# A change to a kernel

A Trainium2 kernel in raw Bass. Each change is traced through the code before it is run; then its result is given, and at the end why.

## The inputs

From the reference program:

~~~python
D_MODEL = 1024
BATCH = 1
SEQ = 256
DEPTH = 2
HEAD_DIM = 64
GROUP_HEADS = 4
GROUP_WIDTH = GROUP_HEADS * HEAD_DIM
N_GROUPS = 4
MIX_WIDTH = N_GROUPS * GROUP_WIDTH
ROPE_THETA = 10000.0
EPS = 1e-6
Q_BLOCK = 128
NEG = -1e30
MLA_Q_RANK = 192
MLA_KV_RANK = 128
MLA_NOPE = 64
MLA_ROPE = 32
MLA_V = 64
MLA_QK = MLA_NOPE + MLA_ROPE
SWA_KV_HEADS = 2
WINDOW = 128
MOBA_BLOCK = 256
MOBA_TOPK = 3
D_FF = 2816
CONV_WIDTH = 3
PLE_DIM = 256
SB_COLS = 3 * GROUP_WIDTH
MLA_COLS = MLA_Q_RANK + MLA_KV_RANK + MLA_ROPE
SWA_COLS = GROUP_WIDTH + 2 * SWA_KV_HEADS * HEAD_DIM
MOBA_COLS = 3 * GROUP_WIDTH
OFF_SB = 0
OFF_MLA = OFF_SB + SB_COLS
OFF_SWA = OFF_MLA + MLA_COLS
OFF_MOBA = OFF_SWA + SWA_COLS
N_IN = OFF_MOBA + MOBA_COLS
kernel_name = 'hybrid_parallel_head_groups_block'
_drawn_inputs = setup_inputs
def setup_inputs(seed: int = 0) -> dict:
    key = jax.random.key(seed)
    ks = jax.random.split(key, 32)
    f32 = jnp.float32
    def nrm(k, shape, fan_in):
        return jax.random.normal(k, shape, f32) * (fan_in ** -0.5)
    def gain(k, shape):
        return 1.0 + 0.05 * jax.random.normal(k, shape, f32)
    L = DEPTH
    return {
        'x': jax.random.normal(ks[0], (BATCH, SEQ, D_MODEL), f32),
        'p': jax.random.normal(ks[1], (DEPTH, BATCH, SEQ, PLE_DIM), f32),
        'positions': jnp.tile(jnp.arange(SEQ, dtype=jnp.int32)[None, :], (BATCH, 1)),
        'attn_norm': gain(ks[2], (L, D_MODEL)),
        'w_in': nrm(ks[3], (L, D_MODEL, N_IN), D_MODEL),
        'mla_q_norm': gain(ks[4], (L, MLA_Q_RANK)),
        'mla_w_uq': nrm(ks[5], (L, MLA_Q_RANK, GROUP_HEADS * MLA_QK), MLA_Q_RANK),
        'mla_kv_norm': gain(ks[6], (L, MLA_KV_RANK)),
        'mla_w_ukv': nrm(ks[7], (L, MLA_KV_RANK, GROUP_HEADS * (MLA_NOPE + MLA_V)), MLA_KV_RANK),
        'mla_q_gain': gain(ks[8], (L, MLA_QK)),
        'mla_k_gain': gain(ks[9], (L, MLA_QK)),
        'swa_q_gain': gain(ks[10], (L, HEAD_DIM)),
        'swa_k_gain': gain(ks[11], (L, HEAD_DIM)),
        'swa_sinks': 0.5 * jax.random.normal(ks[12], (L, GROUP_HEADS), f32),
        'moba_q_gain': gain(ks[13], (L, HEAD_DIM)),
        'moba_k_gain': gain(ks[14], (L, HEAD_DIM)),
        'group_norm': gain(ks[15], (L, MIX_WIDTH)),
        'w_o': nrm(ks[16], (L, MIX_WIDTH, D_MODEL), MIX_WIDTH * 2 * DEPTH),
        'ffn_norm': gain(ks[17], (L, D_MODEL)),
        'w_up': nrm(ks[18], (L, D_MODEL, 2 * D_FF), D_MODEL),
        'conv_w': nrm(ks[19], (L, CONV_WIDTH, 2 * D_FF), CONV_WIDTH),
        'conv_b': 0.01 * jax.random.normal(ks[20], (L, 2 * D_FF), f32),
        'w_down': nrm(ks[21], (L, D_FF, D_MODEL), D_FF * 2 * DEPTH),
        'ple_proj': nrm(ks[22], (L, PLE_DIM, D_MODEL), PLE_DIM * 2 * DEPTH),
        'ple_gate': nrm(ks[23], (L, D_MODEL, D_MODEL), D_MODEL),
    }
def setup_inputs(seed=0):
    import zlib
    import numpy as np
    out = dict(_drawn_inputs(seed))
    spreads = {}
    factors = {'mla_q_norm': 4.667,
     'mla_q_gain': 4.278,
     'mla_k_gain': 4.526,
     'swa_q_gain': 4.066,
     'swa_k_gain': 4.485,
     'swa_sinks': 64.0,
     'moba_q_gain': 4.8,
     'moba_k_gain': 4.567,
     'conv_b': 8.0}
    for name, (base, spread) in spreads.items():
        noise = np.random.default_rng([zlib.crc32(name.encode()), seed]).standard_normal(out[name].shape)
        drawn = base * np.exp(spread * noise) if base else spread * noise
        out[name] = __import__('jax').numpy.asarray(drawn.astype(out[name].dtype))
    for name, factor in factors.items():
        out[name] = (out[name] * factor).astype(out[name].dtype)
    return out
~~~

## The kernel

This version passes the check below. Parts that the changes do not touch are left out, as marked.

~~~python
from contextlib import ExitStack
import numpy as np
import concourse.bass as bass
from concourse import mybir
F32 = mybir.dt.float32
F32R = mybir.dt.float32r
BF16 = mybir.dt.bfloat16
I32 = mybir.dt.int32
ALU = mybir.AluOpType
ACT = mybir.ActivationFunctionType
AX = mybir.AxisListType
P = 128
D = 1024
SEQ = 256
DEPTH = 2
TT = SEQ // P
KT = D // P
H = 4
HD = 64
# ... lines 20 to 23 left out
QR, KVR = 192, 128
NOPE, PE_DIM = 64, 32
QK = NOPE + PE_DIM
DFF = 2816
FT = DFF // P
PLE = 256
# ... lines 30 to 32 left out
MLA_COLS = QR + KVR + PE_DIM
# ... lines 34 to 37 left out
S_MLAQ, S_MLAK = 256, 256 + QK
# ... lines 39 to 42 left out
S_ROW = -(-S_ALL // 16) * 16
RING = 3
# ... lines 45 to 77 left out
MAGIC = 1.5 * 2.0 ** 23
TWO_PI = [6.28125, 0.0019353071693331003, 1.0253691153482577e-11]
# ... lines 80 to 88 left out
ST_X = _cols(8)
ST_L = _cols(8)
# ... lines 91 to 100 left out
ST_G = _cols(16)
# ... lines 102 to 135 left out
def build(nc, x_in, p_cols, positions, w_in, w_uq, w_ukv, attn_cols, norm_gains,
          small_gains, w_o, w_up, conv_cols, w_down, ple_proj, ple_gate, out):
    with ExitStack() as ctx:
        def sb(name, shape, dt=F32):
            return ctx.enter_context(nc.sbuf_tensor(name, shape, dt))
        def sem(name):
            return ctx.enter_context(nc.semaphore(name))
        with nc.sbuf_tensor("raw", [P, DEEP, SLOT], F32) as raw:
# ... lines 144 to 146 left out
        rope_c = sb("rope_c", [P, TT, HD])
        ident_b = sb("ident_b", [P, P], BF16)
        inv_freq = sb("inv_freq", [P, HD // 2])
        wh1 = sb("wh1", [P, SLOT + UP_AT], F32R)
        rope_s = sb("rope_s", [P, TT, HD])
# ... lines 152 to 166 left out
        rope_c32 = sb("rope_c32", [P, TT, PE_DIM])
        rope_s32 = sb("rope_s32", [P, TT, PE_DIM])
        kpe = sb("kpe", [P, TT, PE_DIM])
# ... lines 170 to 184 left out
        rot = sb("rot", [P, TT, 512])
        uq_h = sb("uq_h", [P, 2, H * QK], F32R)
        tmp = sb("tmp", [P, 1024])
        with nc.sbuf_tensor("pT_l", [P, 2, SEQ], F32R) as pT_l:
            pass
        pT = sb("pT", [P, 2, SEQ])
# ... lines 191 to 204 left out
        pr = sb("pr", [P, 2, TT, 512])
# ... lines 206 to 215 left out
        neg_ones = sb("neg_ones", [P, P])
        neg_tri_r = sb("neg_tri_r", [P, P], F32R)
        neg_ones_r = sb("neg_ones_r", [P, P], F32R)
        sg = sb("sg", [P, S_ROW])
        conv = sb("conv", [P, 4, 2 * FT])
        pos_i = sb("pos_i", [P, TT], I32)
        pos_f = sb("pos_f", [P, TT])
        st = sb("st", [P, ST_ALL])
        ps = ctx.enter_context(nc.psum_tensor("ps", [P, 8, 512], F32))
        mk = hT[:].rearrange("p k n -> p (k n)")[:, 0:TT * H * QK].rearrange(
            "p (t h n) -> p t h n", t=TT, h=H)
        mq = lat[:, 0:768].rearrange("p (t h n) -> p t h n", t=TT, h=H)
        mkv = pr[:, 0].rearrange("p t (h n) -> p t h n", h=H)
        pp = [pr[:, t, half] for t in range(TT) for half in range(2)]
# ... lines 230 to 260 left out
        tmp2 = tmp[:].rearrange("p (t n) -> p t n", t=TT)
        raw_landed = [sem(f"raw_landed{n}") for n in range(DEEP)]
        h_made = sem("h_made")
        l_made = sem("l_made")
        ffn_l_made = sem("ffn_l_made")
        w_used = sem("w_used")
        x_landed = [sem(f"x_landed{t}") for t in range(TT)]
        pos_landed = sem("pos_landed")
        gcol_landed = sem("gcol_landed")
# ... lines 270 to 276 stand in the diff
        block = ctx.enter_context(nc.Block())
        def load_small(eng, layer):
            eng.dma_start(sg[:, 0:S_ALL], small_gains[layer].partition_broadcast(P)
                          ).then_inc(F["sg_landed"], 16)
            eng.dma_start(uq[:, 0, :], w_uq[layer][0:P, :]).then_inc(F["uq_landed"], 16)
            for rows in (slice(0, QR - P), slice(QR - P, P)):
                eng.dma_start(uq[rows, 1, :], w_uq[layer][P:QR, :]).then_inc(F["uq2_landed"], 16)
# ... lines 284 to 289 left out
        def stat(a, n=1):
            return st[:, a:a + n]
        def per_head(ap, width):
            return ap.unsqueeze(2).broadcast_to([P, ap.shape[1], width])
# ... lines 294 to 298 left out
        def lows(layer, u):
            return layer * LOWS[U_POOL] + LOWS[u + 1]
# ... lines 301 to 343 left out
        def _(pool):
            for t, v in ((neg_half, -0.5), (ident, 0.0), (causal, 0.0), (above, 0.0),
                         (neg_tri, -1.0), (neg_ones, -1.0)):
                pool.memset(t[:], v).then_inc(consts_made, 1)
            for j in range(HD // 2):
                freq = float(np.float32(ROPE_THETA ** (-2.0 * j / HD)))
                last = pool.memset(inv_freq[:, j:j + 1], freq)
            last.then_inc(consts_made, 1)
            pool.wait_ge(consts_made, 7)
            for t, op, fill, sign in ((ident, ALU.not_equal, 1.0, 1), (causal, ALU.is_ge, NEG, 1),
                                      (above, ALU.is_gt, NEG, -1), (neg_tri, ALU.is_ge, 0.0, 1)):
                pool.affine_select(out=t[:], in_=t[:], compare_op=op, fill=fill, base=0,
                                   pattern=[[-sign, P]], channel_multiplier=sign
                                   ).then_inc(consts_made, 1)
            pool.wait_ge(consts_made, 8)
            pool.tensor_copy(ident_b[:], ident[:]).then_inc(consts_made, 1)
            pool.wait_ge(consts_made, 12)
            steps = [0]
            def chained(ins):
                steps[0] += 1
                ins.then_inc(pool_step, 1)
                pool.wait_ge(pool_step, steps[0])
            def mean(a, n, width):
                return pool.tensor_scalar(stat(a, n), stat(a, n), 1.0 / width, EPS, ALU.mult,
                                          ALU.add)
            def inverse_root(a, n):
                return pool.tensor_tensor(stat(a + n, n), stat(a, n), neg_half[:, 0:n], ALU.pow)
            for layer in range(DEPTH):
                base = before(layer)
                def low(u, done=ffn_l_made):
                    slot, n = u % DEEP, COLS[u]
                    pool.wait_ge(h_made, highs(layer, u))
                    pool.tensor_tensor(wl[:, slot, 0:n], raw[:, slot, 0:n],
                                       w_high(u)[:, 0:n].bitcast(F32), ALU.subtract
                                       ).then_inc(done, 1)
                def x_root(n, t):
                    if n:
                        pool.wait_ge(F["mean_ready"], base["mean_ready"] + t + 1)
                    else:
                        pool.wait_ge(F["x_squared"], base["x_squared"] + 2 * t + 2)
                        chained(pool.tensor_tensor(stat(ST_X + 4 + t), stat(ST_X + 2 * t),
                                                   stat(ST_X + 2 * t + 1), ALU.add))
                        chained(mean(ST_X + 4 + t, 1, 1))
                    pool.tensor_tensor(stat(ST_X + 6 + t), stat(ST_X + 4 + t), neg_half[:, 0:1],
                                       ALU.pow).then_inc(F["roots"], 1)
                def group_root(n):
                    pool.wait_ge(F["group_sq"], base["group_sq"] + TT * (n + 1))
                    chained(mean(ST_G + 4 * n, TT, GW))
                    inverse_root(ST_G + 4 * n, TT).then_inc(F["roots"], 1)
                def query_scale(rs, r, width):
                    pool.tensor_scalar(stat(rs, 8).rearrange("p (t h) -> p t h", t=TT), r,
                                       width ** -0.5, 0.0, ALU.mult, ALU.add
                                       ).then_inc(F["roots"], 1)
                def heads_root(a, kh, rs, n, group=None):
                    m = TT * (H + kh)
                    pool.wait_ge(F["sums_ready"], base["sums_ready"] + n)
                    chained(mean(a, m, HD))
                    sums, r = (stat(o, m).rearrange("p (t h) -> p t h", t=TT) for o in (a, a + m))
# ... lines 402 to 406 left out
                    power(slice(H, H + kh)).then_inc(F["roots"], 1)
                    if group is not None:
                        group_root(group)
                    chained(power(slice(0, H)))
                    query_scale(rs, r[:, :, 0:H], HD)
                if layer == 0:
                    for z in (qk_sb, qk_moba, qk_swa):
                        pool.memset(z[:, 0:H, :], 0.0).then_inc(consts_made, 1)
# ... lines 415 to 420 stand in the diff
                            return sg[:, a:a + n].unsqueeze(1).broadcast_to([P, TT, n])
                        for o, table, g in (
                                (gc[:, i], rope_c[:], gain(c, HD)),
                                (gs[:, i, :, 0:32], rope_s[:, :, 0:32], gain(c + 32, 32)),
                                (gs[:, i, :, 32:64], rope_s[:, :, 32:64], gain(c, 32))):
                            last = pool.tensor_tensor(o, table, g, ALU.mult)
                    last.then_inc(F["tables"], 1)
                pool.wait_ge(F["sums_ready"], base["sums_ready"] + 1)
                mean(ST_L, 2, QR)
# ... lines 430 to 438 stand in the diff
                                           .broadcast_to([P, TT, H]), ALU.add))
                chained(mean(ST_M, 16, QK))
                pool.tensor_tensor(stat(ST_M + 24, 8), stat(ST_M + 8, 8), neg_half[:, 0:8],
                                   ALU.pow).then_inc(F["roots"], 1)
# ... lines 443 to 448 stand in the diff
                for n in range(1, 4):
                    group_root(n)
                for t in range(TT):
                    x_root(1, t)
                pool.wait_ge(F["hn_ready"], base["hn_ready"] + 4)
                for u in (*range(U_POOL, U_DOWN + DVE_FROM), *range(U_GATE, UNITS)):
                    if u == U_GATE:
                        pool.wait_ge(F["sevens_added"], base["sevens_added"] + 1)
                    low(u)
                if layer + 1 < DEPTH:
                    pool.wait_ge(F["sg_landed"], 16 * (layer + 2))
                    make_tables()
        @block.scalar
        def _(act):
            act.dma_start(gcol[:], attn_cols).then_inc(gcol_landed, 16)
            def x_square(i):
                t, c = quarter(i)
                return act.activation(hn[:, t, c], x[:, t, c], ACT.Square, scale=D ** -0.5,
                                      accum_out=stat(ST_X + i))
            for layer in range(DEPTH):
                base = before(layer)
                def high(u, halves=None):
                    slot, n, c = u % DEEP, COLS[u], 0
                    act.wait_ge(raw_landed[slot],
                                (layer * (UNITS // DEEP) + u // DEEP + 1) * 16)
                    last = u - RING
                    while last in WHOLE:
                        last -= RING
                    act.wait_ge(w_used, layer * UNITS + last + 1 + RING)
                    if halves:
                        c = n // 2
                        act.activation(w_high(u)[:, 0:c], raw[:, slot, 0:c], ACT.Copy
                                       ).then_inc(F[halves], 1)
                    act.activation(w_high(u)[:, c:n], raw[:, slot, c:n], ACT.Copy
                                   ).then_inc(h_made, 1)
# ... lines 484 to 495 left out
                def latent_high(a, unit, layer, name):
                    n = COLS[unit]
                    act.wait_ge(raw_landed[unit], (layer * (UNITS // DEEP) + 1) * 16)
                    act.activation(a[:, 0:n], raw[:, unit, 0:n], ACT.Copy).then_inc(F[name], 1)
                def copied(dst, src, ready, n, done, **kw):
                    if ready == "unit":
# ... lines 502 to 505 left out
                def rooted(dst, src, t, name, n, done):
                    if name == "unit":
                        unit_done(act, layer, n)
                    else:
                        act.wait_ge(F[name], base[name] + n)
                    act.activation(dst, src, ACT.Identity, scale=stat(ST_X + 6 + t)
                                   ).then_inc(F[done], 1)
                def exps(g, rs, den, order=PAIRED, parts=range(PARTS)):
# ... lines 514 to 517 left out
                    for part in parts:
                        act.wait_ge(F["softmax_bias"], base["softmax_bias"] + PARTS * g + part + 1)
                        cols = range(ST_ALL)[part_heads(order, part)]
                        w = PART_COLS[part]
                        w = (w.stop - w.start) // len(cols)
                        for i, col in enumerate(cols):
                            c = PART_COLS[part].start + i * w
                            act.activation(pb[:, c:c + w],
                                           ps[:, PART_BANKS[part], i * w:(i + 1) * w], ACT.Exp,
                                           bias=stat(NB + col), scale=stat(rs + col),
                                           accum_out=stat(den + col)
# ... lines 529 to 533 left out
                def group_squares(n):
# ... lines 535 to 539 left out
                    for t in range(TT):
                        src = hn[:, t, c:c + GW] if n else ps[:, 3, t * GW:(t + 1) * GW]
                        act.activation(junk(t), src, ACT.Square,
                                       accum_out=stat(ST_G + 4 * n + t)
# ... lines 544 to 556 left out
                else:
                    for t in range(TT):
                        act.wait_ge(x_landed[t], 16)
                        for half in range(2):
                            x_square(2 * t + half).then_inc(F["x_squared"], 1)
                    act.dma_start(pos_i[:], positions).then_inc(pos_landed, 16)
                    x_high(0, AT_START)
                    latent_high(pt_r, M_MLA_B, 0, "mla_high")
                high(M_SB_Q, halves="sbq_high")
                if layer == 0:
# ... lines 567 to 588 stand in the diff
                for o, w in ((uq_h, uq), (ukv_h, ukv)):
                    act.activation(o[:], w[:], ACT.Copy).then_inc(F["up_high"], 1)
                high(4)
                for t in range(TT):
                    copied(cT_h[:, :, t * P:(t + 1) * P],
                           ps[:, 4 + t, 0:384].rearrange("p (k n) -> p k n", k=3),
                           "lat_T", 1 + t, "cT_ready")
                high(5)
                act.dma_start(ng[:], norm_gains[layer, D:3 * D].partition_broadcast(P)
                              ).then_inc(F["ng_landed"], 16)
                for t in range(TT):
                    copied(mq[:, t].rearrange("p h n -> p (h n)"), ps[:, 4 + 2 * t, 0:H * QK],
                           "mla_up", 1 + t, "mla_up_ready")
                    copied(pr[:, 0, t, :], ps[:, 5 + 2 * t, :], "lat_T", 2, "mla_up_ready")
                act.wait_ge(F["mla_up_ready"], base["mla_up_ready"] + 4)
                act.wait_ge(F["sums_ready"], base["sums_ready"] + 1)
                act.activation(rot[:, :, 0:H * QK], mq.rearrange("p t h n -> p t (h n)"),
                               ACT.Square).then_inc(F["squared"], 1)
                for t in range(TT):
                    act.activation(
                        tmp[:, t * 256:(t + 1) * 256].rearrange("p (h n) -> p h n", h=H),
                        mkv[:, t, :, 0:NOPE], ACT.Square).then_inc(F["squared"], 1)
                for t in range(TT):
                    rooted(v_sb[:, t, :], ps[:, t, 0:256], t, "unit", M_SB_V, "v_ready")
# ... lines 613 to 628 left out
                for t in range(TT):
                    rooted(pr[:, 1, t, :], ps[:, 2 + t, :], t, "unit", M_MOBA_B, "pr_ready")
                act.wait_ge(F["pr_ready"], base["pr_ready"] + 4)
                act.wait_ge(F["sums_ready"], base["sums_ready"] + 2)
                act.activation(rot[:], pr[:, 1], ACT.Square).then_inc(F["squared"], 1)
                def mT_out(t):
                    for a in range(2):
                        copied(mT[0:QK, a, :, t * P:(t + 1) * P],
                               ps[0:QK, a, :].rearrange("p (k n) -> p k n", k=H),
# ... lines 638 to 652 left out
                for t in range(TT):
                    rooted(pr[:, 1, t, 0:384], ps[:, SWA_BANKS[t], 0:384], t, "unit", M_SWA_B,
                           "pr_ready")
                    act.activation(v_swa[:, t, :], ps[:, SWA_BANKS[t], 384:512], ACT.Identity,
                                   scale=stat(ST_X + 6 + t)).then_inc(F["v_ready"], 1)
                act.wait_ge(F["pr_ready"], base["pr_ready"] + 6)
                act.activation(tmp2[:, :, 0:384], pr[:, 1, :, 0:384], ACT.Square
                               ).then_inc(F["squared"], 1)
# ... lines 661 to 686 left out
                act.wait_ge(F["p_landed"], base["p_landed"] + 16)
                act.activation(pT_h[:], pT[:], ACT.Copy).then_inc(F["proj_high"], 1)
# ... lines 689 to 696 left out
                act.activation(stat(SNK, 8), stat(SNK, 8), ACT.Exp).then_inc(F["sink_exp"], 1)
# ... lines 698 to 721 left out
                def taps(s, half):
                    par, bank = s % 2, 4 * (1 - s % 2) + 2 * half
                    act.wait_ge(F["halves_summed"], base["halves_summed"] + 2 * s + half + 1)
                    for j in range(2):
                        f = s * 2 + half * FT + j
                        act.activation(cv[par][:, 2 * half + j, :], ps[:, bank + j, 0:SEQ],
                                       ACT.Identity, bias=conv[:, 3, f:f + 1],
                                       scale=conv[:, 2, f:f + 1]).then_inc(F["tap2"], 1)
# ... lines 730 to 752 left out
                act.wait_ge(F["conv_landed"], base["conv_landed"] + 16)
# ... lines 754 to 799 left out
        def _(pe):
            pe.sem_inc(w_used, RING)
            pe.wait_ge(consts_made, 6)
# ... lines 803 to 805 left out
            pe.wait_ge(consts_made, 12)
            for layer in range(DEPTH):
                base = before(layer)
                def unit(u):
# ... lines 810 to 814 left out
                    elif u < U_POOL:
                        pe.wait_ge(l_made, lows(layer, u))
# ... lines 817 to 1036 left out
                pe.wait_ge(F["roots_wide"], base["roots_wide"] + 1)
# ... lines 1038 to 1049 left out
                if layer == 0:
                    pe.wait_ge(consts_made, 15)
# ... lines 1052 to 1065 left out
                pe.wait_ge(F["pr_ready"], base["pr_ready"] + 2)
# ... lines 1067 to 1105 left out
                pe.wait_ge(F["pr_ready"], base["pr_ready"] + 3)
# ... lines 1107 to 1129 left out
                pe.wait_ge(F["pr_ready"], base["pr_ready"] + 4)
# ... lines 1131 to 1167 left out
                def project_last():
# ... lines 1169 to 1183 left out
                    pe.wait_ge(l_made, lows(layer, u))
# ... lines 1185 to 1197 left out
                pe.wait_ge(F["pr_ready"], base["pr_ready"] + 6)
# ... lines 1199 to 1348 left out
                slot, high = unit(U_GATE)
# ... lines 1350 to 1369 left out
                def gate(n, t, half):
                    (k0, m), (slot, high), b = GATE_ROWS[n], unit(U_GATE + n), 2 * t + half
# ... lines 1372 to 1385 left out
                        mm = gate(n, 1, half)
                        if half == 1:
                            mm.then_inc(w_used, 1)
                        if half == 1 and n == 2 and layer + 1 < DEPTH:
                            x_T(x, AT_START, ("x_done", 0), quarters=(0, 1))
                    if half == 0:
                        mm.then_inc(F["gate_ready"], 1)
# ... lines 1393 to 1437 stand in the diff
                dve.wait_ge(F["xT_ready"], base["xT_ready"] + k + 1)
                c = slice(4 * half, 4 * half + 4)
                tt(hT[:, c, t * P:(t + 1) * P],
                   ps[:, AT_START[k], :].rearrange("p (k n) -> p k n", k=4),
                   gcol[:, layer, c].unsqueeze(2).broadcast_to([P, 4, P]), ALU.mult
                   ).then_inc(F["hT_ready"], 1)
            for layer in range(DEPTH):
                base = before(layer)
                def x_mean(t):
                    dve.wait_ge(F["x_squared"], base["x_squared"] + 4 + 2 * t + 2)
                    stt(stat(ST_X + 4 + t), stat(ST_X + 2 * t), EPS, stat(ST_X + 2 * t + 1),
                        ALU.add, ALU.add).then_inc(F["mean_ready"], 1)
                def norm(n):
                    for i in range(4):
# ... lines 1452 to 1454 left out
                        dve.wait_ge(F["roots"], base["roots"] + 13 * n + t + 1)
                        g = ng[:, G_FFN + c.start:G_FFN + c.stop]
                        stt(hn[:, t, c], x[:, t, c], stat(ST_X + 6 + t), g, ALU.mult, ALU.mult
                            ).then_inc(F["hn_ready"], 1)
                def x_low(n, banks, quarters=range(4)):
                    for k in quarters:
# ... lines 1461 to 1466 left out
                        tt(l[o], src, h[o].bitcast(F32), ALU.subtract
                           ).then_inc(F["xT_low"], 1)
                def latent_low(o, a, unit, n, high, low):
                    dve.wait_ge(F[high], n)
                    c = slice(0, COLS[unit])
                    tt(o[:, c], raw[:, unit, c], a[:, c].bitcast(F32), ALU.subtract
                       ).then_inc(F[low], 1)
                def rotate(i, c, n):
# ... lines 1475 to 1477 left out
                    src, r, o = view(pr[:, 1]), view(rot), view(tmp2)
                    last = tt(r, src, gc[:, i].unsqueeze(2).broadcast_to([P, TT, n, HD]), ALU.mult)
                    for a in range(2):
                        last = tt(o[:, :, :, a * w:(a + 1) * w],
                                  src[:, :, :, (1 - a) * w:(2 - a) * w],
                                  gs[:, i, :, a * w:(a + 1) * w].unsqueeze(2)
                                  .broadcast_to([P, TT, n, w]), ALU.mult)
                    return last
                def rotated(kh, name):
                    if kh == H:
                        tt(rot[:], rot[:], tmp2, ALU.add).then_inc(F[name], 1)
                        return
                    for t in range(TT):
                        order = [ap[:, t, 0:GW].rearrange("p (a b n) -> p b a n", a=2, b=2)
                                 for ap in (rot, tmp2)]
                        tt(pr[:, 1, t, 0:GW].rearrange("p (b a n) -> p b a n", a=2, b=2),
# ... lines 1494 to 1497 left out
                def low(u, halves=False):
                    slot, n, c = u % DEEP, COLS[u], 0
                    if halves:
                        c = n // 2
                        dve.wait_ge(F["sbq_high"], base["sbq_high"] + 1)
                        tt(wl[:, slot, 0:c], raw[:, slot, 0:c], w_high(u)[:, 0:c].bitcast(F32),
                           ALU.subtract).then_inc(F["sbq_low"], 1)
                    dve.wait_ge(h_made, highs(layer, u))
                    tt(wl[:, slot, c:n], raw[:, slot, c:n], w_high(u)[:, c:n].bitcast(F32),
                       ALU.subtract).then_inc(l_made, 1)
                def split_unit(u):
# ... lines 1509 to 1514 left out
                    tt(wl[:, slot, 0:n], raw[:, slot, 0:n], high.bitcast(F32), ALU.subtract
                       ).then_inc(l_made, 1)
                def low_part(u, part):
# ... lines 1518 to 1523 left out
                    last = tt(wl[:, slot, c], raw[:, slot, c], w_high(u)[:, c].bitcast(F32),
                              ALU.subtract)
                    if part:
                        last.then_inc(l_made, 1)
                def group_low(n):
                    g = GROUP_ORDER[n]
                    dve.wait_ge(F["mix_ready"], base["mix_ready"] + n + 1)
                    tt(mixed(False, g), ps[:, 7, :].rearrange("p (k n) -> p k n", k=2),
                       mixed(True, g).bitcast(F32), ALU.subtract).then_inc(F["mix_low"], 1)
                def sums_made(ins, k):
                    ins.then_inc(F["sums_ready"], 1)
# ... lines 1535 to 1540 left out
                def keys_scaled(a, kh, root):
                    dve.wait_ge(F["roots"], base["roots"] + root)
# ... lines 1543 to 1547 left out
                def row_max(g, rs, order=PAIRED, sinks=None):
                    if g:
                        dve.wait_ge(F["probs_ready"], base["probs_ready"] + 8 * g)
                    for part in range(PARTS):
                        heads = part_heads(order, part)
# ... lines 1553 to 1555 left out
                        dve.wait_ge(F["scores_ready"], base["scores_ready"] + PARTS * g + part + 1)
                        chained(dve.tensor_reduce(
                            col(MX), ps[:, PART_BANKS[part], :].rearrange("p (h n) -> p h n", h=n),
                            AX.X, ALU.max))
                        if sinks is None:
                            stt(col(NB), col(MX), -1.0, col(rs), ALU.mult, ALU.mult
# ... lines 1562 to 1564 left out
                        sink = sg[:, sinks + h0:sinks + h0 + n]
                        chained(tt(col(MX), col(MX), col(rs), ALU.mult))
                        chained(tt(col(MX), col(MX), sink, ALU.max))
                        ts(col(NB), col(MX), -1.0, None, ALU.mult
                           ).then_inc(F["softmax_bias"], 1)
                        tt(col(SNK), sink, col(MX), ALU.subtract).then_inc(F["sink_arg"], 1)
                def probs_out(g):
                    dve.wait_ge(F["pv_ready"], base["pv_ready"] + g + 1)
                    for part in range(2 if g else PARTS):
                        dve.wait_ge(F["probs_T"], base["probs_T"] + PARTS * g + part + 1)
                        dve.tensor_copy(pt[:, PART_COLS[part]], ps[:, PART_BANKS[part], :]
# ... lines 1576 to 1585 left out
                def divided(n, bank, den):
                    chained(dve.reciprocal(stat(RDEN, 8), stat(den, 8)))
                    dve.wait_ge(F["o_T"], base["o_T"] + n + 1)
                    tt(out_heads(n), ps[:, bank, :].rearrange("p (t h n) -> p t h n", t=TT, h=H),
                       stat(RDEN, 8).rearrange("p (t h) -> p t h", t=TT).unsqueeze(3)
                       .broadcast_to([P, TT, H, HD]), ALU.mult).then_inc(F["group_out"], 1)
                def group_norm(n):
                    dve.wait_ge(F["roots"], base["roots"] + (10 + n if n else 9))
                    c = GROUP_ORDER[n] * GW
                    for t in range(TT):
                        o, g = hn[:, t, c:c + GW], ng[:, G_GROUP + c:G_GROUP + c + GW]
                        src = o if n else ps[:, 3, t * GW:(t + 1) * GW]
                        last = stt(o, src, stat(ST_G + 4 * n + 2 + t), g, ALU.mult, ALU.mult)
                    last.then_inc(F["group_done"], 1)
                if layer == 0:
                    dve.wait_ge(gcol_landed, 16)
                    for k in range(4):
                        turned(layer, k)
                    x_low(0, AT_START)
                    latent_low(wl[:, M_MLA_B], pt_r, M_MLA_B, 1, "mla_high", "mla_low")
                else:
                    x_low(0, AT_START, (0, 1))
# ... lines 1608 to 1623 stand in the diff
                for a, c, w in ((ST_L, 0, QR), (ST_L + 2, QR, KVR), (ST_PE, QR + KVR, PE_DIM)):
                    last = dve.tensor_reduce(stat(a, 2), rot[:, :, c:c + w], AX.X, ALU.add)
                sums_made(last, 1)
                def rope32(o, src, scratch, shape):
                    full, half = [*shape, PE_DIM], [*shape, 16]
                    def table(a, c, w):
                        a = a[:, :, c:c + w]
                        return a if len(shape) == 2 else a.unsqueeze(2).broadcast_to([*shape, w])
                    one, two = scratch
                    tt(one, src, table(rope_c32, 0, PE_DIM), ALU.mult)
                    at = [slice(None)] * (len(shape))
                    for a in range(2):
                        last = tt(two[(*at, slice(a * 16, a * 16 + 16))],
                                  src[(*at, slice(16 - a * 16, 32 - a * 16))],
                                  table(rope_s32, a * 16, 16), ALU.mult)
                    chained(last)
                    return tt(o, one, two, ALU.add)
                kp = tmp[:, 512:576].rearrange("p (t n) -> p t n", t=TT)
# ... lines 1642 to 1649 stand in the diff
                        v = pr[:, 0, t, c:c + w]
                        stt(v, v, stat(ST_L + 4 + 2 * j + t), sg[:, g:g + w], ALU.mult, ALU.mult)
                    o = pr[:, 0, t, LAT_TWICE:LAT_TWICE + P].rearrange("p (a n) -> p a n", a=2)
                    v, g = (a.unsqueeze(1).broadcast_to([P, 2, QR - P]) for a in (
                        pr[:, 0, t, P:QR], sg[:, S_QN + P:S_QN + QR]))
                    last = stt(o, v, stat(ST_L + 4 + t), g, ALU.mult, ALU.mult)
                    last.then_inc(F["lat_done"], 1)
                dve.wait_ge(F["row_root"], base["row_root"] + 1)
                dve.tensor_copy(rrow[:], ps[:, 7, 256:512]).then_inc(F["rrow_ready"], 1)
                dve.wait_ge(F["up_high"], base["up_high"] + 2)
                for o, w, h in ((uq_l, uq, uq_h), (ukv_l, ukv, ukv_h)):
                    tt(o[:], w[:], h[:].bitcast(F32), ALU.subtract).then_inc(F["up_low"], 1)
                for t in range(TT):
                    dve.wait_ge(F["cT_ready"], base["cT_ready"] + t + 1)
                    tok = slice(t * P, (t + 1) * P)
                    src = ps[:, 4 + t, 0:384].rearrange("p (k n) -> p k n", k=3)
                    tt(cT_l[:, 0:3:2, tok], src[:, 0:3:2], cT_h[:, 0:3:2, tok].bitcast(F32),
                       ALU.subtract)
                    o = cT_h[QR - P:P, 1, tok]
                    tt(o, src[QR - P:P, 1], o.bitcast(F32), ALU.subtract).then_inc(F["cT_low"], 1)
                def sb_rooted(rows, heads, bank, scale):
                    c = ps[rows, bank, :].rearrange("p (k n) -> p k n", k=2)
# ... lines 1672 to 1677 stand in the diff
                dve.wait_ge(F["rrow_ready"], base["rrow_ready"] + 1)
                unit_done(dve, layer, M_SB_Q)
                for rows, heads in EVEN_ODD:
                    sb_rooted(rows, heads, 2, HD ** -0.5)
                unit_done(dve, layer, M_SB_K)
                sb_rooted(slice(0, P), slice(H, H + 2), 3, 1.0)
                low(5)
                dve.wait_ge(F["squared"], base["squared"] + 5)
                dve.tensor_reduce(stat(ST_M, 8),
                                  rot[:, :, 0:H * QK].rearrange("p t (h n) -> p t h n", n=QK),
                                  AX.X, ALU.add)
                sums_made(dve.tensor_reduce(
                    stat(ST_M + 8, 8), tmp[:, 0:512].rearrange("p (h n) -> p h n", n=NOPE),
                    AX.X, ALU.add), 2)
                q8 = mq.rearrange("p t h n -> p (t h) n")
                chained(tt(q8, q8, sg[:, S_MLAQ:S_MLAQ + QK].unsqueeze(1)
                           .broadcast_to([P, 8, QK]), ALU.mult))
                qpe = mq[:, :, :, NOPE:QK]
                rope32(qpe, qpe, [tmp[:, 512 + 256 * a:768 + 256 * a].rearrange(
                    "p (t h n) -> p t h n", t=TT, h=H) for a in range(2)], [P, TT, H]
                    ).then_inc(F["mla_qk"], 1)
                dve.wait_ge(F["roots"], base["roots"] + 4)
                rk = stat(ST_M + 24, 8).rearrange("p (t h) -> p t h", t=TT)
                chained(tt(mk[:, :, :, 0:NOPE], mkv[:, :, :, 0:NOPE],
                           rk.unsqueeze(3).broadcast_to([P, TT, H, NOPE]), ALU.mult))
                k8 = mk[:].rearrange("p t h n -> p (t h) n")[:, :, 0:NOPE]
                tt(k8, k8, sg[:, S_MLAK:S_MLAK + NOPE].unsqueeze(1).broadcast_to([P, 8, NOPE]),
                   ALU.mult)
                tt(mk[:, :, :, NOPE:QK], kpe[:].unsqueeze(2).broadcast_to([P, TT, H, PE_DIM]),
                   rk.unsqueeze(3).broadcast_to([P, TT, H, PE_DIM]), ALU.mult
# ... lines 1708 to 1710 left out
                split_unit(M_SWA_B)
                for b in range(3):
                    c = slice(b * 512, (b + 1) * 512)
                    dve.wait_ge(F["sb_log"], base["sb_log"] + b + 1)
                    stt(sb_sp[:, c], ps[:, 4 + b, :], 0.0, sb_e[:, c], ALU.max, ALU.add
                        ).then_inc(F["sb_soft"], 1)
                for b in range(3):
                    c = slice(b * 512, (b + 1) * 512)
                    dve.wait_ge(F["sp_high"], base["sp_high"] + b + 1)
                    tt(pt_r[:, c], sb_sp[:, c], sp_h[b].bitcast(F32), ALU.subtract
                       ).then_inc(F["sp_low"], 1)
                dve.wait_ge(F["squared"], base["squared"] + 6)
                head_sums(ST_B, H, rot, 3)
# ... lines 1724 to 1727 left out
                chained(rotate(3, GW, H))
                rotated(H, "moba_qk")
                out_copied(0, 3)
                dve.wait_ge(F["squared"], base["squared"] + 7)
# ... lines 1732 to 1753 left out
                tt(wl[:, U_PROJ % DEEP, :], raw[:, U_PROJ % DEEP, :], proj_h[:].bitcast(F32),
                   ALU.subtract).then_inc(F["proj_low"], 1)
# ... lines 1756 to 1765 left out
                def add_to_x(name, unit, done, quarters=range(4)):
                    for b in quarters:
# ... lines 1768 to 1772 left out
                        tt(x[:, t, c], x[:, t, c], ps[:, b, :], ALU.add).then_inc(F[done], 1)
                low_part(U_FFN, 0)
                add_to_x("wo_done", U_PROJ - 1, "x_mid", (0, 1))
                tt(pT_l[:], pT[:], pT_h[:].bitcast(F32), ALU.subtract).then_inc(F["proj_low"], 1)
# ... lines 1777 to 1783 left out
                def summed(s, half):
# ... lines 1785 to 1787 left out
                    tt(o, o, low_halves[half], ALU.add).then_inc(F["halves_summed"], 1)
                    dve.wait_ge(F["halves_summed"], base["halves_summed"] + 2 * s + half + 1)
                def taps(s, half):
                    par, bank = s % 2, 4 * (1 - s % 2) + 2 * half
                    for tap, name, before in ((1, "tap1", "tap2"), (0, "conv_done", "tap1")):
                        d = 2 - tap
                        for j in range(2):
# ... lines 1795 to 1798 left out
                            stt(o, ps[:, bank + j, 0:SEQ - d], conv[:, tap, f:f + 1], o,
                                ALU.mult, ALU.add).then_inc(F[name], 1)
                def product(s):
# ... lines 1802 to 1805 left out
                    tt(o, g, cv[s % 2][:, 2:4, :], ALU.mult).then_inc(F["prod"], 1)
# ... lines 1807 to 1810 left out
                dve.wait_ge(F["conv_landed"], base["conv_landed"] + 16)
# ... lines 1812 to 1820 left out
                def weight_sums(i):
# ... lines 1822 to 1829 left out
                    tt(t3, b12, b22, ALU.add).then_inc(F["w_sums"], 1)
                    for n, (o, one, two) in enumerate(((b12, b12, b11), (t2, b12, b22),
                                                       (t4, t2, b21))):
                        tt(o, one, two, ALU.add).then_inc(F["w_sums"], 1)
                        if n < 2:
                            dve.wait_ge(F["w_sums"], base["w_sums"] + 4 * i + n + 2)
                def act_sums(i):
# ... lines 1837 to 1844 left out
                    tt(s4, a12, s2, ALU.add).then_inc(F["a_sums"], 1)
# ... lines 1846 to 1881 left out
                tt(parts[0], parts[0], minus_both, ALU.add).then_inc(F["sevens_added"], 1)
# ... lines 1883 to 1888 left out
                for b in range(4):
# ... lines 1890 to 1894 left out
                    tt(x[:, t, c], x[:, t, c], hn[:, t, c], ALU.add).then_inc(F["x_done"], 1)
# ... lines 1896 to 1898 left out
def kernel(x, p, positions, attn_norm, w_in, mla_q_norm, mla_w_uq, mla_kv_norm, mla_w_ukv,
# ... lines 1900 to 1911 left out
    conv_cols = np.concatenate([taps, bias], axis=2)
    p_cols = a["p"][:, 0].transpose(0, 2, 1).reshape(DEPTH, PLE // P, P, SEQ).transpose(0, 2, 1, 3)
# ... lines 1914 to 1926 left out
~~~

## The check

Each version is built for the chip and then run in the instruction-level simulator with its race detector on. The run must end, and the outputs must be finite and agree with the reference within bounds. A version can fail by a data race, a semaphore race, a deadlock, NaN or inf, wrong values, a read of memory that it has not written, or a refusal by the build. The simulator fills memory that was never written with NaN and refuses most reads of bytes that still belong to an earlier tile. The race detector takes semaphore waits and drains, with what follows from them, as order. Queue order serves between TensorE's matmuls and transposes, except in the row-tile case below; on another engine it does not order a compute instruction's write after an earlier compute instruction's read, whatever the distance. It also counts as data races, when nothing orders them, two engines on one PSUM bank and 32-partition quadrant, reads included; two matmuls from different row tiles of one tiling mode into one bank and quadrant; and two Pool instructions in which different Q7 cores both read or both write the same 16 partitions, the cores being counted from each operand's start partition. A wait on an engine's compute instruction covers its earlier compute instructions. Most reads of SBUF or PSUM bytes last written under another tensor's name are refused, padding included.

## Change 1, to the kernel above

~~~diff
--- before.py
+++ after.py
@@ -270,7 +270,7 @@
         out_landed = sem("out_landed")
         consts_made = sem("consts_made")
         signs_made = sem("signs_made")
-        rope_step, rope_arg, rope_sin = sem("rope_step"), sem("rope_arg"), sem("rope_sin")
+        rope_arg, rope_sin = sem("rope_arg"), sem("rope_sin")
         rope_done = sem("rope_done")
         dve_step, pool_step = sem("dve_step"), sem("pool_step")
         F = {name: sem(name) for name in PER_LAYER}
@@ -415,6 +415,39 @@
                     pool.wait_ge(consts_made, 15)
                 for t in range(TT):
                     x_root(0, t)
+                def rope_angles():
+                    ts, tt = pool.tensor_scalar, pool.tensor_tensor
+                    angle, turns, part = tmp[:, 128:192], tmp[:, 192:256], tmp[:, 256:320]
+                    pool.wait_ge(pos_landed, 16)
+                    chained(pool.tensor_copy(pos_f[:], pos_i[:]))
+                    for t in range(TT):
+                        chained(ts(angle[:, t * 32:(t + 1) * 32], inv_freq[:], pos_f[:, t:t + 1],
+                                   None, ALU.mult))
+                    chained(ts(turns, angle, float(1.0 / (2.0 * np.pi)), MAGIC, ALU.mult,
+                               ALU.add))
+                    chained(ts(turns, turns, -MAGIC, None, ALU.add))
+                    for length in TWO_PI:
+                        chained(ts(part, turns, length, None, ALU.mult))
+                        chained(tt(angle, angle, part, ALU.subtract))
+                    pi = 3.1415925
+                    chained(ts(tmp[:, 0:64], angle, pi, -pi, ALU.min, ALU.max))
+                    chained(ts(part, tmp[:, 0:64], 0.0, 2.0, ALU.max, ALU.mult))
+                    chained(tt(part, tmp[:, 0:64], part, ALU.subtract))
+                    ts(tmp[:, 64:128], part, float(np.pi / 2), None, ALU.add
+                       ).then_inc(rope_arg, 1)
+                def rope_tables():
+                    pool.wait_ge(rope_sin, 2)
+                    pool.tensor_copy(rope_c[:, :, 32:64], rope_c[:, :, 0:32])
+                    chained(pool.tensor_scalar(rope_s[:, :, 0:32], rope_s[:, :, 32:64], -1.0, None,
+                                               ALU.mult))
+                    for a in range(2):
+                        pool.tensor_copy(rope_c32[:, :, a * 16:(a + 1) * 16],
+                                         rope_c[:, :, 0:32:2])
+                        last = pool.tensor_copy(rope_s32[:, :, a * 16:(a + 1) * 16],
+                                                rope_s[:, :, a * 32:(a + 1) * 32:2])
+                    last.then_inc(rope_done, 1)
+                if layer == 0:
+                    rope_angles()
                 def make_tables():
                     for i, c in enumerate((S_SWAQ, S_SWAK, S_MOBAQ, S_MOBAK)):
                         def gain(a, n):
@@ -430,9 +463,7 @@
                 chained(mean(ST_L + 2, 2, KVR))
                 inverse_root(ST_L, 4).then_inc(F["roots"], 1)
                 if layer == 0:
-                    pool.wait_ge(F["sg_landed"], base["sg_landed"] + 16)
-                    pool.wait_ge(rope_done, 1)
-                    make_tables()
+                    rope_tables()
                 pool.wait_ge(F["sums_ready"], base["sums_ready"] + 2)
                 ssk = stat(ST_M + 8, 8).rearrange("p (t h) -> p t h", t=TT)
                 chained(pool.tensor_tensor(ssk, ssk, stat(ST_PE, 2).unsqueeze(2)
@@ -443,6 +474,11 @@
                 chained(pool.tensor_tensor(stat(ST_M + 16, 8), stat(ST_M, 8), neg_half[:, 0:8],
                                            ALU.pow))
                 query_scale(RS_MLA, stat(ST_M + 16, 8).rearrange("p (t h) -> p t h", t=TT), QK)
+                if layer == 0:
+                    pool.wait_ge(l_made, lows(layer, M_SWA_B))
+                    pool.wait_ge(F["sg_landed"], base["sg_landed"] + 16)
+                    pool.wait_ge(rope_done, 1)
+                    make_tables()
                 heads_root(ST_B, H, RS_MOBA, 3)
                 low(U_WO, F["out_low"])
                 heads_root(ST_S, 2, RS_SWA, 4, group=0)
@@ -567,22 +603,22 @@
                     act.wait_ge(consts_made, 12)
                     for o, t in ((neg_tri_r, neg_tri), (neg_ones_r, neg_ones)):
                         act.activation(o[:], t[:], ACT.Copy).then_inc(signs_made, 1)
+                act.dma_start(pT[:], p_cols[layer]).then_inc(F["p_landed"], 16)
+                act.dma_start(conv[:], conv_cols[layer]).then_inc(F["conv_landed"], 16)
+                high(3)
+                act.wait_ge(F["roots"], base["roots"] + 2)
+                for t in range(TT):
+                    rooted(pr[:, 0, t, 0:MLA_COLS], ps[:, t, 0:MLA_COLS], t, "unit", M_MLA_B,
+                           "pr_ready")
+                for t in range(TT):
+                    act.wait_ge(F["pr_ready"], base["pr_ready"] + t + 1)
+                    act.activation(rot[:, t, 0:MLA_COLS], pr[:, 0, t, 0:MLA_COLS], ACT.Square
+                                   ).then_inc(F["squared"], 1)
                 if layer == 0:
                     act.wait_ge(rope_arg, 1)
                     for table, a in ((rope_s[:, :, 32:64], 0), (rope_c[:, :, 0:32], 64)):
                         act.activation(table, tmp[:, a:a + 64].rearrange("p (t n) -> p t n", t=TT),
                                        ACT.Sin).then_inc(rope_sin, 1)
-                act.dma_start(pT[:], p_cols[layer]).then_inc(F["p_landed"], 16)
-                act.dma_start(conv[:], conv_cols[layer]).then_inc(F["conv_landed"], 16)
-                high(3)
-                act.wait_ge(F["roots"], base["roots"] + 2)
-                for t in range(TT):
-                    rooted(pr[:, 0, t, 0:MLA_COLS], ps[:, t, 0:MLA_COLS], t, "unit", M_MLA_B,
-                           "pr_ready")
-                for t in range(TT):
-                    act.wait_ge(F["pr_ready"], base["pr_ready"] + t + 1)
-                    act.activation(rot[:, t, 0:MLA_COLS], pr[:, 0, t, 0:MLA_COLS], ACT.Square
-                                   ).then_inc(F["squared"], 1)
                 act.wait_ge(F["uq_landed"], base["uq_landed"] + 16)
                 act.wait_ge(F["uq2_landed"], base["uq2_landed"] + 32)
                 act.wait_ge(F["ukv_landed"], base["ukv_landed"] + 16)
@@ -1393,45 +1429,11 @@
         @block.vector
         def _(dve):
             tt, stt, ts = dve.tensor_tensor, dve.scalar_tensor_tensor, dve.tensor_scalar
-            rope_steps = [0]
             steps = [0]
-            def rope_chained(ins):
-                rope_steps[0] += 1
-                ins.then_inc(rope_step, 1)
-                dve.wait_ge(rope_step, rope_steps[0])
             def chained(ins):
                 steps[0] += 1
                 ins.then_inc(dve_step, 1)
                 dve.wait_ge(dve_step, steps[0])
-            def rope_angles():
-                dve.wait_ge(pos_landed, 16)
-                rope_chained(dve.tensor_copy(pos_f[:], pos_i[:]))
-                dve.wait_ge(consts_made, 7)
-                angle, turns = tmp[:, 128:192], tmp[:, 192:256]
-                for t in range(TT):
-                    rope_chained(ts(angle[:, t * 32:(t + 1) * 32], inv_freq[:], pos_f[:, t:t + 1],
-                                    None, ALU.mult))
-                rope_chained(ts(turns, angle, float(1.0 / (2.0 * np.pi)), MAGIC, ALU.mult,
-                                ALU.add))
-                rope_chained(ts(turns, turns, -MAGIC, None, ALU.add))
-                for part in TWO_PI:
-                    rope_chained(stt(angle, turns, -part, angle, ALU.mult, ALU.add))
-                pi = 3.1415925
-                rope_chained(ts(tmp[:, 0:64], angle, pi, -pi, ALU.min, ALU.max))
-                rope_chained(ts(tmp[:, 64:128], tmp[:, 0:64], -1.0, None, ALU.mult))
-                rope_chained(tt(tmp[:, 64:128], tmp[:, 64:128], tmp[:, 0:64], ALU.min))
-                ts(tmp[:, 64:128], tmp[:, 64:128], float(np.pi / 2), None, ALU.add
-                   ).then_inc(rope_arg, 1)
-            def rope_tables():
-                dve.wait_ge(rope_sin, 2)
-                dve.tensor_copy(rope_c[:, :, 32:64], rope_c[:, :, 0:32])
-                chained(ts(rope_s[:, :, 0:32], rope_s[:, :, 32:64], -1.0, None, ALU.mult))
-                for a in range(2):
-                    dve.tensor_copy(rope_c32[:, :, a * 16:(a + 1) * 16], rope_c[:, :, 0:32:2])
-                    last = dve.tensor_copy(rope_s32[:, :, a * 16:(a + 1) * 16],
-                                           rope_s[:, :, a * 32:(a + 1) * 32:2])
-                last.then_inc(rope_done, 1)
-                dve.wait_ge(rope_done, 1)
             def turned(layer, k):
                 base = before(layer)
                 t, half = divmod(k, 2)
@@ -1608,16 +1610,17 @@
                     for k in range(2, 4):
                         turned(layer, k)
                         x_low(0, AT_START, (k,))
+                def roots_wide():
+                    dve.wait_ge(F["roots"], base["roots"] + 2)
+                    for t in range(TT):
+                        last = ts(tmp[:, 768 + t * P:768 + (t + 1) * P], neg_ones[:],
+                                  stat(ST_X + 6 + t), -1.0, ALU.mult, ALU.mult)
+                    last.then_inc(F["roots_wide"], 1)
                 if layer == 0:
-                    rope_angles()
+                    roots_wide()
                 low(M_SB_Q, halves=True)
-                dve.wait_ge(F["roots"], base["roots"] + 2)
-                for t in range(TT):
-                    last = ts(tmp[:, 768 + t * P:768 + (t + 1) * P], neg_ones[:],
-                              stat(ST_X + 6 + t), -1.0, ALU.mult, ALU.mult)
-                last.then_inc(F["roots_wide"], 1)
-                if layer == 0:
-                    rope_tables()
+                if layer:
+                    roots_wide()
                 low(3)
                 dve.wait_ge(F["sg_landed"], base["sg_landed"] + 16)
                 dve.wait_ge(F["squared"], base["squared"] + 2)
@@ -1642,8 +1645,11 @@
                 chained(tt(kp, pr[:, 0, :, QR + KVR:MLA_COLS],
                            sg[:, S_MLAK + NOPE:S_MLAK + QK].unsqueeze(1)
                            .broadcast_to([P, TT, PE_DIM]), ALU.mult))
-                chained(rope32(kpe[:], kp, [tmp[:, 576 + 64 * a:640 + 64 * a].rearrange(
-                    "p (t n) -> p t n", t=TT) for a in range(2)], [P, TT]))
+                def key_rotation():
+                    chained(rope32(kpe[:], kp, [tmp[:, 576 + 64 * a:640 + 64 * a].rearrange(
+                        "p (t n) -> p t n", t=TT) for a in range(2)], [P, TT]))
+                if layer:
+                    key_rotation()
                 dve.wait_ge(F["roots"], base["roots"] + 3)
                 for t in range(TT):
                     for j, (c, w, g) in enumerate(((0, P, S_QN), (QR, KVR, S_KVN))):
@@ -1672,6 +1678,9 @@
                     stt(qk_sb[rows, heads, :], c, scale,
                         rrow[rows].unsqueeze(1).broadcast_to([rows.stop - rows.start, 2, SEQ]),
                         ALU.mult, ALU.mult).then_inc(F["sbT_ready"], 1)
+                if layer == 0:
+                    dve.wait_ge(rope_done, 1)
+                    key_rotation()
                 low(4)
                 if layer == 0:
                     dve.wait_ge(consts_made, 15)
~~~

### Trace

1. The diff by hunk.
 - Semaphores: `rope_step` is dropped; `rope_arg`, `rope_sin` and `rope_done` stay.
 - Pool, layer 0: `rope_angles` comes after `x_root(0, t)` and writes `pos_f` and `tmp[:, 0:320]`. `rope_tables` is defined there too.
 - Pool, after the latent roots: `rope_tables()` stands where `make_tables()` stood.
 - Pool, after `query_scale(RS_MLA...)`: `make_tables()` now follows waits on `l_made`, `sg_landed` and `rope_done`.
 - ACT: the two Sin activations move after the `rot` squares.
 - DVE: the rope helpers are removed, with the waits `pos_landed`, `consts_made` 7, `rope_sin` 2 and `rope_done` 1.
 - DVE: `roots_wide` (`tmp[:, 768:1024]`) goes ahead of `low(M_SB_Q)` in layer 0.
 - DVE: `key_rotation` goes after `sb_rooted` in layer 0, behind `rope_done`.

2. Are the constants ready for Pool's angles? `inv_freq` is memset by Pool, the last memset giving `consts_made` 7, and Pool passes `pool.wait_ge(consts_made, 12)` before the layers. `pos_i` is covered by `pos_landed` 16, from the one DMA that ACT issues after its x squares. `pos_f` is written by the chained copy before it is read. All three have writers ordered ahead.

3. Arithmetic of the angles. The t trips fill `angle` columns 0:32 and 32:64, that is `tmp[:, 128:192]`. `turns` is `tmp[:, 192:256]` and `part` is `tmp[:, 256:320]`, all disjoint. Adding and removing `MAGIC` rounds the turn count. Each of the three `TWO_PI` trips forms `part = turns * length` and then `angle - part`. At position 255 there are about 41 turns: 41 * 6.28125 is a short product, and 41 * 0.0019353 is about 0.079 with a rounding error near 4e-9. The split multiply therefore loses nothing of note against the former fused op.
 After the clamp, `part = max(a, 0) * 2`, then `a - part`. For a = 1 this gives 1 - 2 = -1; for a = -1 it gives -1 - 0 = -1. That is -|a|, as the removed min gave. Adding pi/2 and taking Sin yields cos(a). The operand order `tmp[:, 0:64]` minus `part` is right.

4. Ordering inside the angles: every instruction but the last is `chained`, incrementing `pool_step` and waiting for it. The last `ts` increments `rope_arg`. ACT's wait on 1 therefore covers the whole sequence. All operands start at partition 0, so each Q7 core keeps to its own 16 partitions; the Trainium skill's GPSIMD page gives core k partitions 16k to 16k+15.

5. Legality: SBUF operands only, and no `scalar_tensor_tensor` is carried over to Pool. Casting int32 to fp32, a [P, 1] scalar, min, max, mult and subtract are ordinary elementwise work. Is a `None` second scalar acceptable on Pool? The printed Pool calls give two operations, while DVE uses the same builder call with one. The Trainium skill does not say that a one-operation form is barred; this remains a small builder risk.

6. Does anything collide on `tmp[:, 0:320]`? The DVE no longer writes there early. `roots_wide` uses 768:1024, `kp` 512:576, and the key scratch 576:704. ACT's later Squares write `tmp[:, 0:512]`, including the bytes that the Sins read. Before those squares ACT executes `act.wait_ge(F["mla_up_ready"], base["mla_up_ready"] + 4)`, whose increments come from ACT copies issued after the Sins. A wait on them covers the Sins, so the write follows the reads. Pool's use is ordered by `rope_arg`. Closed.

7. Lost DVE wait on `consts_made` 7: `roots_wide` reads `neg_ones`, a Pool memset. It first waits `roots` at base + 2, which Pool posts after those memsets and its wait for 12. That order stands in for the removed one. The stat columns are those same roots. `roots` needs ACT's `x_squared`, issued early, so putting this wait before `low(M_SB_Q)` adds no cycle.

8. Layer 0 cycle through Sin. Pool: roots 1 and 2, angles, wait `sums_ready` 1, root 3, wait `rope_sin` 2. ACT needs `roots` 2 for the latent copies, squares them to `squared` 2, then waits `rope_arg`, which depends only on `pos_landed` and Pool. The DVE turns `squared` 2 into `sums_ready` 1. No arrow leads back from the tables into these steps.

9. `rope_tables`: two Sins give `rope_sin` 2. The copy to `rope_c` 32:64 precedes the chained negation into `rope_s` 0:32, and that wait covers both. For a = 0, `rope_s32` columns 0:16 read the negated half with stride 2; for a = 1, columns 16:32 read 32:64 with stride 2. The last copy increments `rope_done`, covering the earlier ones. Values match the removed version.

10. Deferred key rotation. `kp` is written and chained before the wait for `roots` 3. Between it and `key_rotation`, the DVE touches `pr`, `rrow`, the low halves and `qk_sb`, not `tmp[:, 512:704]`; ACT writes only 0:512. `rope_done` orders the `rope_c32` and `rope_s32` reads. `kpe` is chained before `mk` reads it, and the query rotation, which reuses 512:1024 as scratch, comes after that chain. PE's reads of 768:1024 are followed by `row_root`, waited on the DVE earlier. Overwriting `pr[:, 0]` is no issue, since `kp` was already taken. In layer 1 the rotation stays in its old place, with tables kept.

11. Can the new `l_made` wait deadlock? Roots by then are 2 + 1 + 1 + 1 = 5. The DVE waits for 4 before building `mk`, then reaches `split_unit(M_SWA_B)`, which posts `l_made`. Pool's next work, `heads_root(ST_B...)`, waits `sums_ready` 3, which the DVE posts from `head_sums` after that split. So nothing Pool could still owe the split is delayed except the tables, and the printed rotations that use `gc` and `gs` come after it. Lines 1708 to 1710 and 1509 to 1514 are left out and not guessed at. Printed increments of `l_made` are all on the DVE, in order; Pool's lows use other semaphores. The count rises through that unit, so no foreign increment meets the wait.

12. `make_tables` still waits for `sg_landed` and `rope_done`, and `F["tables"]` still rises after its last op. Layer 1's call is untouched. The wait guarding the next `sg` load is left out.

13. Weighing: arithmetic, memory order and semaphore cycles all close. The riskiest new access is ACT's Square over the Sin's input in `tmp`, closed by the `mla_up_ready` + 4 wait. What remains is the one-operation Pool form and the left-out lines around the later tables. The forecast is a pass.

Verdict before the run: it passes the check (chance of passing: 83 in 100).

### Result

The version passed the check. It also gave the right result on a Trainium2 chip.

## Why change 1 passed

A near version failed with a data race:

~~~text
RaceCondition: Single-core race (core 0)
WRITE(pr) without proper synchronization with prior op READ(pr) which is DVE instruction #31, but this WRITE is only synchronized with DVE instructions through #30.
Prior Instruction I-5895 : DVE TensorTensor wait:S[rope_done]>=1 out=[dt.float32@tmp_set+512:[[1024, 128], [1, 64]]] in=[dt.float32@pr_set+320:[[2048, 128], [512, 2], [1, 32]], dt.float32@sg_set+416:[[784, 128], [0, 2], [1, 32]]] op=AluOpType.mult  update:S[dve_step]++1
[cut]
~~~

From that version to this one:

~~~diff
--- before.py
+++ after.py
@@ -1642,9 +1642,9 @@
                     chained(last)
                     return tt(o, one, two, ALU.add)
+                kp = tmp[:, 512:576].rearrange("p (t n) -> p t n", t=TT)
+                chained(tt(kp, pr[:, 0, :, QR + KVR:MLA_COLS],
+                           sg[:, S_MLAK + NOPE:S_MLAK + QK].unsqueeze(1)
+                           .broadcast_to([P, TT, PE_DIM]), ALU.mult))
                 def key_rotation():
-                    kp = tmp[:, 512:576].rearrange("p (t n) -> p t n", t=TT)
-                    chained(tt(kp, pr[:, 0, :, QR + KVR:MLA_COLS],
-                               sg[:, S_MLAK + NOPE:S_MLAK + QK].unsqueeze(1)
-                               .broadcast_to([P, TT, PE_DIM]), ALU.mult))
                     chained(rope32(kpe[:], kp, [tmp[:, 576 + 64 * a:640 + 64 * a].rearrange(
                         "p (t n) -> p t n", t=TT) for a in range(2)], [P, TT]))
~~~

The change holds because only the key rotation is deferred in layer 0, while the multiply that reads `pr[:, 0, :, QR + KVR:MLA_COLS]` stays ahead of `dve.wait_ge(F["roots"], base["roots"] + 3)` and of the normalisation that ends in `F["lat_done"]`. That read covers columns 320 to 351. ACT later overwrites the whole row with `copied(pr[:, 0, t, :], ps[:, 5 + 2 * t, :], "lat_T", 2, "mla_up_ready")`, a wait on PE's transposes. The chain `lat_done`, PE, `lat_T` can cover a read that stands ahead of `lat_done`, and so can the `"mla_up"` wait that ACT passes just before this copy; PE's side of both is left out of the print.

In the near version the read sat inside `key_rotation`, so in layer 0 it ran after the `rope_done` wait and the `cT_low` subtracts, ahead of `low(4)` and the `sb_rooted` calls. The message shows it: a DVE multiply waiting on `S[rope_done]>=1`, reading `pr_set+320`, counted as #31, while the write of `pr` was ordered only through #30. The message does not name the writer; it is likely that ACT copy. Nothing held the copy back until the moved read was done.

The deciding rule, from the stated check, is that a wait on a compute instruction covers it and the earlier compute instructions on that engine, not later ones. Here `kp` is chained into `tmp[:, 512:576]` first, so the deferred rotation no longer reads `pr`.

The trace in hindsight. The forecast was right. Step 10 decided it with "`kp` was already taken", though it gave the point one clause, did not name ACT's later copy into `pr[:, 0, t, :]`, and did not follow the `lat_done` to `lat_T` chain; step 13 ranked the Square over the Sin's input as riskiest instead. Step 10's "ACT writes only 0:512" holds for the printed ACT writes to `tmp` in that stretch. One detail of step 10 is false: the DVE does not touch `qk_sb` between `kp` and `key_rotation`, because the rotation follows only the definition of `sb_rooted` and its calls come after `low(4)`; step 1's "after `sb_rooted`" holds for the definition alone. The slip does not change the verdict, since `qk_sb` is not among the rotation's operands. The pass settles step 5's doubt about the one-operation form on Pool: it was built, simulated and run on the chip. Steps 10, 11 and 13 leaned on left-out PE and DVE lines, which the run covers for this version.

To carry over. When a computation is deferred past a point where its source buffer is released to another engine, check each source read against the increment that lets the next writer in, and keep that read ahead of it even if the rest moves.
